# A change to a kernel

A Trainium2 kernel in Tile for eight cores. Each change is traced through the code before it is run; then its result is given, and at the end why.

## The inputs

From the reference program:

~~~python
D_MODEL = 2048
BATCH = 1
SEQ = 512
DEPTH = 1
CHUNK = 64
HEAD_DIM = 64
EPS = 1e-5
A_Q_HEADS = 16
A_KV_HEADS = 4
A_GROUP = A_Q_HEADS // A_KV_HEADS
A_WINDOW = 128
A_PREV_CHUNKS = A_WINDOW // CHUNK - 1
A_WIDTH = A_Q_HEADS * HEAD_DIM
A_KV_WIDTH = A_KV_HEADS * HEAD_DIM
B_HEADS = 16
B_PREV_CHUNKS = 8
B_REL_CLIP = 256
B_WIDTH = B_HEADS * HEAD_DIM
IN_WIDTH = A_WIDTH + 2 * A_KV_WIDTH + 3 * B_WIDTH
D_FF = 4 * D_MODEL
NEG_INF = -1e30
kernel_name = "gated_chunk_hybrid_swa_relbias_encoder"
_drawn_inputs = setup_float32
def setup_float32(seed: int = 0) -> dict:
    key = jax.random.key(0)
    ks = jax.random.split(key, 16)
    f32 = jnp.float32
    def w(k, shape, fan_in):
        return jax.random.normal(k, shape, f32) * (fan_in ** -0.5)
    return {
        "x": jax.random.normal(ks[0], (BATCH, SEQ, D_MODEL), f32),
        "norm_mix_g": 1.0 + 0.05 * jax.random.normal(ks[1], (DEPTH, D_MODEL), f32),
        "w_in": w(ks[2], (DEPTH, D_MODEL, IN_WIDTH), D_MODEL),
        "a_sinks": 0.5 * jax.random.normal(ks[3], (DEPTH, A_KV_HEADS, A_GROUP), f32),
        "b_rel_bias": 0.1 * jax.random.normal(ks[4], (DEPTH, B_HEADS, 2 * B_REL_CLIP + 1), f32),
        "w_branch_a": w(ks[5], (DEPTH, A_WIDTH, D_MODEL), A_WIDTH),
        "w_branch_b": w(ks[6], (DEPTH, B_WIDTH, D_MODEL), B_WIDTH),
        "w_gate": w(ks[7], (DEPTH, D_MODEL, 2 * D_MODEL), D_MODEL),
        "w_out": w(ks[8], (DEPTH, D_MODEL, D_MODEL), D_MODEL),
        "norm_mlp_g": 1.0 + 0.05 * jax.random.normal(ks[9], (DEPTH, D_MODEL), f32),
        "w_mlp_in": w(ks[10], (DEPTH, D_MODEL, D_FF), D_MODEL),
        "w_mlp_out": w(ks[11], (DEPTH, D_FF, D_MODEL), D_FF),
        "norm_final_g": 1.0 + 0.05 * jax.random.normal(ks[12], (D_MODEL,), f32),
    }
def setup_float32(seed=0):
    import zlib
    import numpy as np
    out = dict(_drawn_inputs(seed))
    spreads = {}
    factors = {'norm_mix_g': 4.055, 'a_sinks': 52.776, 'b_rel_bias': 8.0, 'norm_mlp_g': 2.921}
    for name, (base, spread) in spreads.items():
        noise = np.random.default_rng([zlib.crc32(name.encode()), seed]).standard_normal(out[name].shape)
        drawn = base * np.exp(spread * noise) if base else spread * noise
        out[name] = __import__('jax').numpy.asarray(drawn.astype(out[name].dtype))
    for name, factor in factors.items():
        out[name] = (out[name] * factor).astype(out[name].dtype)
    return out
def setup_inputs():
    return {k: jnp.asarray(v).astype(jnp.bfloat16) for k, v in setup_float32(0).items()}
~~~

## The kernel

This version passes the check below.

~~~python
import numpy as np
import concourse.bass as bass
import concourse.tile as tile
from concourse import mybir
dt = mybir.dt
BF, F32 = dt.bfloat16, dt.float32
AF = mybir.ActivationFunctionType
OP = mybir.AluOpType
AX = mybir.AxisListType
ALL = ("core_a", "core_b", "hbm")
NEG = -1.0e30
EPS = 1e-5
def input_shard_spec():
    return {
        "x": (None, ALL, None),
        "b_rel_bias": (None, ALL, None),
        "w_branch_a": (None, None, ALL),
        "w_branch_b": (None, None, ALL),
        "w_out": (None, None, ALL),
        "norm_mlp_g": (None, ALL),
        "w_mlp_in": (None, None, ALL),
        "w_mlp_out": (None, ALL, None),
    }
def _consts():
    import ml_dtypes
    p = np.arange(128)[:, None]
    q = np.arange(128)[None, :]
    j = np.arange(256)[None, :]
    ident = (p == q).astype(np.float32)
    pair = (p % 64 == q % 64).astype(np.float32)
    grp = (p % 16 == q % 16).astype(np.float32)
    dist = np.abs(p - j + 128).astype(np.float32)
    lo = np.where(p < 64, 64, 128)
    mask = np.where((j >= lo) & (j < lo + 128), 0.0, NEG).astype(np.float32)
    flip = (p + q == 127).astype(np.float32)
    c = np.concatenate([ident, pair, grp, dist, mask, flip], axis=1)
    slopes = (2.0 ** (-8.0 * np.arange(1, 17) / 16)).astype(np.float32)
    return c.astype(ml_dtypes.bfloat16), -slopes.reshape(1, 16)
def kernel(tc, ins, outs):
    nc = tc.nc
    out = outs[0]
    G = [list(range(8))]
    cnp, snp = _consts()
    c_dram = nc.inline_tensor(cnp, name="kconsts")
    s_dram = nc.inline_tensor(snp, name="kslopes")
    rext_d = nc.dram_tensor("rext_scratch", [2, 640], BF)
    x = ins["x"][0]
    w_in = ins["w_in"][0]
    w_gate = ins["w_gate"][0]
    from contextlib import ExitStack
    with ExitStack() as es:
        wp = es.enter_context(tc.sbuf_pool(name="wp", bufs=1))
        cp = es.enter_context(tc.sbuf_pool(name="cp", bufs=1))
        ap_ = es.enter_context(tc.sbuf_pool(name="actp", bufs=1))
        ps = es.enter_context(tc.psum_pool(name="ps", bufs=1))
        early = ExitStack()
        ep = early.enter_context(tc.sbuf_pool(name="ep", bufs=1))
        PE, SP, POOL = mybir.EngineType.PE, mybir.EngineType.SP, mybir.EngineType.Pool
        es.enter_context(tc.manual_schedule(engines={PE, SP, POOL}))
        def acc(shape, dtype=F32):
            return ps.tile(shape, dtype, name="bank", tag="bank", bufs=8)
        SYNC = mybir.DependencyInfo(mybir.DependencyClass.Sync, mybir.DependencyReason.DATA)
        paced = []
        def paced_load(dst, src, lag=2):
            d = nc.sync.dma_start(out=dst, in_=src)
            if len(paced) >= lag:
                tc.add_manual_dep(d.ins, paced[-lag].ins.name, SYNC, reason="pace")
            paced.append(d)
        xown = ep.tile([128, 1024], BF, name="xown")
        nc.sync.dma_start(out=xown[0:64], in_=x[:, 0:1024])
        nc.scalar.dma_start(out=xown[64:128], in_=x[:, 1024:2048])
        cst = cp.tile([128, 1024], BF, name="cst")
        nc.sync.dma_start(out=cst[:, 0:384], in_=c_dram[:, 0:384])
        pid = nc.partition_id()
        ident = cst[:, 0:128]
        grow = cp.tile([18, 128], BF, name="grow")
        nc.gpsimd.dma_start(out=grow[0:16], in_=ins["norm_mix_g"].rearrange("o (k p) -> (o k) p", p=128))
        nc.gpsimd.dma_start(out=grow[16:18], in_=ins["norm_mlp_g"].rearrange("o (k p) -> (o k) p", p=128))
        kvo = (pid // 2) * 64
        col = [(0, kvo + 1024, 64), (64, kvo + 1280, 64), (128, pid * 128, 128), (256, pid * 128 + 2560, 128),
               (384, pid * 128 + 1536, 128), (512, pid * 128 + 3584, 128)]
        wv = w_in.rearrange("(s j p) c -> j p s c", s=4, j=4, p=128)
        win = []
        for j in range(4):
            w = ep.tile([128, 4, 640], BF, name=f"win{j}")
            for (d0, s0, n) in col:
                nc.sync.dma_start(out=w[:, :, d0:d0 + n], in_=wv[j][:, :, bass.ds(s0, n)])
            win.append(w)
            if j == 0:
                tab = ep.tile([2, 513], BF, name="tab")
                nc.sync.dma_start(out=tab[:], in_=ins["b_rel_bias"][0])
            if j == 1:
                nc.sync.dma_start(out=cst[:, 384:1024], in_=c_dram[:, 384:1024])
        slope = cp.tile([128, 2], F32, name="slope")
        nc.sync.dma_start(out=slope[:], in_=s_dram[:, bass.ds(pid * 2, 2)].to_broadcast([128, 2]))
        sink_b = cp.tile([128, 2], BF, name="sink_b")
        nc.sync.dma_start(out=sink_b[:], in_=ins["a_sinks"].rearrange("o a b -> o (a b)")[:, bass.ds(pid * 2, 2)].to_broadcast([128, 2]))
        wg = wp.tile([128, 16, 2, 256], BF, name="wg")
        for ab in range(2):
            for hf in range(2):
                paced_load(wg[:, 8 * hf:8 * hf + 8, ab, :],
                           w_gate[1024 * hf:1024 * hf + 1024, bass.ds(pid * 256 + 2048 * ab, 256)].rearrange("(k p) c -> p k c", p=128))
        wbr = wp.tile([128, 2, 8, 256], BF, name="wbr")
        paced_load(wbr[:, 0], ins["w_branch_a"][0].rearrange("(k p) c -> p k c", p=128))
        paced_load(wbr[:, 1], ins["w_branch_b"][0].rearrange("(k p) c -> p k c", p=128))
        wo = wp.tile([128, 16, 256], BF, name="wo")
        for hf in range(2):
            paced_load(wo[:, 8 * hf:8 * hf + 8], ins["w_out"][0, 1024 * hf:1024 * hf + 1024].rearrange("(k p) c -> p k c", p=128))
        gf = cp.tile([128, 256], BF, name="gf")
        nc.sync.dma_start(out=gf[:], in_=ins["norm_final_g"].rearrange("(f o n) -> f o n", f=8, o=1).to_broadcast([8, 16, 256]))
        wmi = wp.tile([128, 16, 1024], BF, name="wmi")
        for kk in range(8):
            paced_load(wmi[:, 2 * kk:2 * kk + 2], ins["w_mlp_in"][0, 256 * kk:256 * kk + 256].rearrange("(k p) c -> p k c", p=128))
        wmo = wp.tile([128, 8, 2048], BF, name="wmo")
        for kk in range(8):
            paced_load(wmo[:, kk], ins["w_mlp_out"][0, 128 * kk:128 * kk + 128])
        rext = ep.tile([2, 640], BF, name="rext")
        nc.gpsimd.tensor_copy(rext[:, 0:256], tab[:, 512:513].to_broadcast([2, 256]))
        nc.gpsimd.tensor_copy(rext[:, 256:640], tab[:, 511:127:-1])
        nc.scalar.dma_start(out=rext_d[:, :], in_=rext[:])
        warm = ep.tile([128, 512], BF, name="warm")
        nc.vector.memset(warm[:], 0.0)
        tiny = cp.tile([128, 1], F32, name="tiny")
        nc.vector.memset(tiny[:], 1.0)
        epst = cp.tile([128, 1], F32, name="epst")
        nc.vector.memset(epst[:], EPS)
        nc.scalar.activation(tiny[:], tiny[:], AF.Sqrt)
        wps = acc([128, 512])
        for _ in range(9):
            nc.tensor.matmul(wps[:], lhsT=warm[:, 0:128], rhs=warm[:], start=True, stop=True)
        f32c = cp.tile([128, 256], F32, name="f32c")
        nc.vector.tensor_copy(f32c[:], cst[:, 128:384])
        pairm, grpm = f32c[:, 0:128], f32c[:, 128:256]
        ss2 = cp.tile([128, 2], F32, name="ss2")
        junk = ep.tile([128, 512], F32, name="junk")
        nc.scalar.activation(junk[:], xown[:, 0:512], AF.Square, accum_out=ss2[:, 0:1])
        junk2 = ep.tile([128, 512], F32, name="junk2")
        nc.vector.tensor_tensor_reduce(out=junk2[:], in0=xown[:, 512:1024], in1=xown[:, 512:1024], scale=1.0, scalar=0.0,
                                       op0=OP.mult, op1=OP.add, accum_out=ss2[:, 1:2])
        stp = acc([128, 1])
        for c in range(2):
            nc.tensor.matmul(stp[:], lhsT=pairm, rhs=ss2[:, c:c + 1], start=(c == 0), stop=(c == 1))
        rstd = cp.tile([128, 1], F32, name="rstd")
        nc.scalar.activation(rstd[:], stp[:], AF.Sqrt, scale=1.0 / 2048, bias=epst[:, 0:1])
        nc.vector.reciprocal(rstd[:], rstd[:])
        dhi = cp.tile([128, 128], BF, name="dhi")
        nc.vector.tensor_scalar_mul(dhi[:], ident, rstd[:, 0:1])
        dlo = cp.tile([128, 128], BF, name="dlo")
        nc.vector.scalar_tensor_tensor(out=dlo[:], in0=ident, scalar=rstd[:, 0:1], in1=dhi[:], op0=OP.mult, op1=OP.subtract)
        gps = acc([128, 18], BF)
        nc.tensor.transpose(gps[:], grow[:], ident[0:18, 0:18])
        gT = cp.tile([128, 4, 4], F32, name="gT")
        nc.vector.tensor_copy(gT[:], gps[:, 0:16].rearrange("p (s j) -> p j s", j=4))
        gm = cp.tile([128, 2], F32, name="gm")
        nc.vector.tensor_copy(gm[:], gps[:, 16:18])
        gmh = cp.tile([128, 2], F32, name="gmh")
        nc.vector.tensor_scalar_mul(gmh[:], gm[:], 0.5)
        xnT = [ap_.tile([128, 8, 4, 64], BF, name=f"xnT{j}", tag="ag", bufs=8) for j in range(4)]
        xo = []
        for j in range(4):
            tpx = acc([128, 2, 128])
            for b in range(2):
                xb = xown[:, 128 * (j + 4 * b):128 * (j + 4 * b) + 128]
                nc.tensor.matmul(tpx[:, b, :], lhsT=xb, rhs=dhi[:], start=True, stop=False)
                nc.tensor.matmul(tpx[:, b, :], lhsT=xb, rhs=dlo[:], start=False, stop=True)
            o = ep.tile([128, 4, 64], BF, name=f"xo{j}")
            nc.vector.tensor_tensor(o[:].rearrange("p (h b) t -> p h b t", h=2), tpx[:].rearrange("p b (h t) -> p h b t", h=2),
                                    gT[:, j].rearrange("p (h b) -> p h b", h=2).unsqueeze(3).to_broadcast([128, 2, 2, 64]), op=OP.mult)
            xo.append(o)
        with tc.collective(replica_groups=G, shared_outs=[t[:] for t in xnT], sems=4) as cc:
            for j in range(4):
                inc = cc.remote_dma_broadcast_einops(xnT[j][:], xo[j][:], remote_sem=cc.sems[j], repeat="R p k t -> S p R k t")
                cc.wait_inc(cc.sems[j], inc, acquire=[xnT[j][:]])
        def xn(k):
            return xnT[k % 4][:, :, k // 4, :]
        xrp = acc([128, 8, 128], BF)
        for b in range(8):
            nc.tensor.transpose(xrp[:, b, :], xown[:, 128 * b:128 * b + 128], ident)
        xrs = ep.tile([128, 2, 8, 64], BF, name="xrs")
        nc.scalar.copy(xrs[:], xrp[:].rearrange("p b (h t) -> p h b t", h=2))
        xT = cp.tile([128, 2, 512], BF, name="xT")
        xTv = xT[:].rearrange("p m (r t) -> p m r t", r=8)
        with tc.collective(replica_groups=G, shared_outs=[xT[:]], sems=1) as cc:
            inc = cc.remote_dma_broadcast_einops(xTv, xrs[:].rearrange("p h b t -> p (h b) t"), remote_sem=cc.sems[0],
                                                 rearrange="R p (S m) t -> S p m R t")
            cc.wait_inc(cc.sems[0], inc, acquire=[xT[:]])
        eb = cp.tile([128, 2, 512], BF, name="eb")
        hks = []
        for h in range(2):
            hk = ep.tile([128, 512], BF, name=f"hk{h}")
            nc.scalar.dma_start(out=hk[:], in_=bass.AP(rext_d, 640 * h, [[1, 128], [1, 512]]))
            hks.append(hk)
        def bias_tables():
            for h in range(2):
                ebp = acc([128, 512])
                nc.tensor.matmul(ebp[:], lhsT=cst[:, 896:1024], rhs=hks[h][:], start=True, stop=True)
                nc.scalar.copy(eb[:, h, :], ebp[:])
            nc.gpsimd.memset(eb[0:64, :, 448:512], NEG)
        ea = cp.tile([128, 2, 256], F32, name="ea")
        for h in range(2):
            nc.vector.scalar_tensor_tensor(out=ea[:, h, :], in0=cst[:, 384:640], scalar=slope[:, h:h + 1], in1=cst[:, 640:896],
                                           op0=OP.mult, op1=OP.add)
        sink = cp.tile([128, 2], F32, name="sink")
        nc.vector.tensor_copy(sink[:], sink_b[:])
        qa = cp.tile([128, 2, 512], BF, name="qa")
        qb = cp.tile([128, 2, 512], BF, name="qb")
        ka = cp.tile([128, 512], BF, name="ka")
        kb = cp.tile([128, 2, 512], BF, name="kb")
        vaT = ep.tile([128, 512], BF, name="vaT")
        vbT = ep.tile([128, 512], BF, name="vbT")
        accs = [acc([128, 512]) for _ in range(5)]
        for j in range(4):
            wj = win[j]
            for m in range(5):
                for k in range(4):
                    nc.tensor.matmul(accs[m][:], lhsT=wj[:, k, 128 * m:128 * m + 128],
                                     rhs=xnT[j][:, :, k, :], start=(j == 0 and k == 0), stop=(j == 3 and k == 3))
            if j == 2:
                bias_tables()
        pkv, pqa, pkb, pqb, pvb = accs
        def dup(dst, src, e0, e1):
            e0(dst[0:64], src)
            e1(dst[64:128], src)
        def act_mul(o, i):
            nc.scalar.mul(o, i, 0.125)
        def dve_mul(o, i):
            nc.vector.tensor_scalar_mul(o, i, 0.125)
        def split(dst, src):
            nc.scalar.copy(dst[0:64], src)
            nc.vector.tensor_tensor(dst[64:128], src, dst[0:64], op=OP.subtract)
        split(ka, pkv[0:64, :])
        nc.vector.tensor_copy(vaT[64:128, :], pkv[64:128, :])
        for h in range(2):
            dup(qa[:, h, :], pqa[64 * h:64 * h + 64, :], act_mul, dve_mul)
        for h in range(2):
            split(kb[:, h, :], pkb[64 * h:64 * h + 64, :])
        for h in range(2):
            dup(qb[:, h, :], pqb[64 * h:64 * h + 64, :], act_mul, dve_mul)
        nc.scalar.copy(vbT[:], pvb[:])
        va = cp.tile([128, 4, 64], BF, name="va")
        vb = cp.tile([128, 4, 128], BF, name="vb")
        vaTs, vbTs = vaT, vbT
        def v_transposes():
            tva = acc([128, 4, 64], BF)
            for t in range(4):
                nc.tensor.transpose(tva[:, t, :], vaTs[64:128, 128 * t:128 * t + 128], cst[64:128, 64:128])
            nc.vector.tensor_copy(va[:], tva[:])
            tvb = acc([128, 4, 128], BF)
            for t in range(4):
                nc.tensor.transpose(tvb[:, t, :], vbTs[:, 128 * t:128 * t + 128], ident)
            nc.scalar.copy(vb[:], tvb[:])
        xTg = cp.tile([128, 2, 512], F32, name="xTg")
        for m in range(2):
            nc.gpsimd.tensor_scalar_mul(xTg[:, m, :], xT[:, m, :], gm[:, m:m + 1])
        gate = ap_.tile([128, 2, 2, 512], BF, name="gate")
        def gate_steps():
            for m in range(2):
                for ab in range(2):
                    pg = acc([128, 512])
                    for k in range(16):
                        nc.tensor.matmul(pg[:], lhsT=wg[:, k, ab, 128 * m:128 * m + 128], rhs=xn(k), start=(k == 0), stop=(k == 15))
                        if k == 15:
                            nc.scalar.activation(gate[:, ab, m, :], pg[:], AF.Tanh, scale=0.5)
                        yield
        gs = gate_steps()
        def gates(n):
            for _ in range(n):
                next(gs, None)
        gates(3)
        v_transposes()
        early.close()
        att_stack = ExitStack()
        sp = att_stack.enter_context(tc.sbuf_pool(name="sp", bufs=2, reuse_waits="tile"))
        st = {}
        def scores(t):
            tok = slice(128 * t, 128 * t + 128)
            wa = 128 if t == 0 else 256
            wb = 128 * (t + 1)
            k0 = 128 * (t + 1) - wa
            mx = sp.tile([128, 4], F32, name="mx", bufs=4)
            sc = []
            for i in range(4):
                h = i % 2
                w = wa if i < 2 else wb
                q, e, ew = (qa, ea, 256) if i < 2 else (qb, eb, 512)
                rhs = ka[:, k0:k0 + w] if i < 2 else kb[:, h, 0:w]
                s_ps = acc([128, 512])
                nc.tensor.matmul(s_ps[:, 0:w], lhsT=q[:, h, tok], rhs=rhs, start=True, stop=True)
                s_sb = sp.tile([128, 512], F32, name="ssb", bufs=6)
                nc.vector.tensor_tensor_reduce(out=s_sb[:, 0:w], in0=s_ps[:, 0:w], in1=e[:, h, ew - w:ew], scale=1.0,
                                               scalar=sink[:, h:h + 1] if i < 2 else -3.0e38,
                                               op0=OP.add, op1=OP.max, accum_out=mx[:, i:i + 1])
                sc.append((s_sb, w))
            nm = sp.tile([128, 4], F32, name="nm", bufs=4)
            nc.vector.tensor_scalar_mul(nm[:], mx[:], -1.0)
            ds = sp.tile([128, 2], F32, name="dsink", bufs=4)
            nc.vector.tensor_tensor(ds[:], sink[:], nm[:, 0:2], op=OP.add)
            sm = sp.tile([128, 4], F32, name="sm", bufs=4)
            pbs = []
            for i in range(4):
                s_sb, w = sc[i]
                pb = sp.tile([128, 512], BF, name="pb", bufs=8)
                nc.scalar.activation(pb[:, 0:w], s_sb[:, 0:w], AF.Exp, bias=nm[:, i:i + 1], accum_out=sm[:, i:i + 1])
                pbs.append((pb, w // 128))
            esk = sp.tile([128, 2], F32, name="esk", bufs=4)
            nc.scalar.activation(esk[:], ds[:], AF.Exp)
            nc.vector.tensor_tensor(sm[:, 0:2], sm[:, 0:2], esk[:], op=OP.add)
            rinv = sp.tile([128, 4], F32, name="rinv", bufs=4)
            nc.vector.reciprocal(rinv[:], sm[:])
            st[t] = dict(pb=pbs, rinv=rinv, pT={})
        def ptrans(t, i):
            pb, nb = st[t]["pb"][i]
            pT_ps = acc([128, 4, 128], BF)
            for b in range(nb):
                nc.tensor.transpose(pT_ps[:, b, :], pb[:, 128 * b:128 * b + 128], ident)
            pT = sp.tile([128, 4, 128], BF, name="pT", bufs=6)
            if i % 2 == 0:
                nc.vector.tensor_copy(pT[:, 0:nb, :], pT_ps[:, 0:nb, :])
            else:
                nc.scalar.copy(pT[:, 0:nb, :], pT_ps[:, 0:nb, :])
            st[t]["pT"][i] = pT
        def pv(t, i):
            if i == 0:
                st[t]["o"] = acc([128, 4, 64])
            o_ps, nb, h = st[t]["o"], st[t]["pb"][i][1], i % 2
            for b in range(nb):
                kt = t + 1 - nb + b
                v = va[:, kt, :] if i < 2 else vb[:, kt, 64 * h:64 * h + 64]
                nc.tensor.matmul(o_ps[:, i, :], lhsT=st[t]["pT"][i][:, b, :], rhs=v, start=(b == 0), stop=(b == nb - 1))
            if i == 3:
                o_sb = sp.tile([128, 4, 64], BF, name="o_sb")
                nc.vector.tensor_tensor(o_sb[:], o_ps[:], st[t]["rinv"][:].unsqueeze(2).to_broadcast([128, 4, 64]), op=OP.mult)
                st[t]["osb"] = o_sb
        attT = [ap_.tile([128, 8, 2, 128], BF, name=f"attT{t}", tag="ag", bufs=8) for t in range(4)]
        aos = [cp.tile([128, 2, 128], BF, name=f"ao{t}") for t in range(4)]
        def otrans(t):
            tpo = acc([128, 2, 128], BF)
            for b in range(2):
                nc.tensor.transpose(tpo[:, b, :], st[t]["osb"][:, 2 * b:2 * b + 2, :].rearrange("p a d -> p (a d)"), ident)
            nc.vector.tensor_copy(aos[t][:], tpo[:])
        def send(cc, j, dst, src, repeat):
            inc = cc.remote_dma_broadcast_einops(dst, src, remote_sem=cc.sems[j], repeat=repeat)
            cc.wait_inc(cc.sems[j], inc, acquire=[dst])
        AGP = "R p m t -> S p R m t"
        scores(0)
        gates(4)
        scores(1)
        gates(2)
        with tc.collective(replica_groups=G, shared_outs=[a[:] for a in attT], sems=4) as cc:
            for t in range(4):
                ptrans(t, 0)
                ptrans(t, 1)
                gates(3)
                pv(t, 0)
                ptrans(t, 2)
                gates(3)
                pv(t, 1)
                ptrans(t, 3)
                gates(3)
                pv(t, 2)
                gates(1)
                pv(t, 3)
                if t < 2:
                    scores(t + 2)
                gates(3)
                otrans(t)
                send(cc, t, attT[t][:], aos[t][:], AGP)
        gates(64)
        att_stack.close()
        sp = es.enter_context(tc.sbuf_pool(name="sp2", bufs=2, reuse_waits="tile"))
        mgT = [ap_.tile([128, 8, 2, 128], BF, name=f"mgT{t}", tag="ag", bufs=8) for t in range(4)]
        with tc.collective(replica_groups=G, shared_outs=[a[:] for a in mgT], sems=4) as cc:
            for t in range(4):
                yp = acc([128, 2, 2, 128])
                for ab in range(2):
                    for m in range(2):
                        for r in range(8):
                            nc.tensor.matmul(yp[:, ab, m, :], lhsT=wbr[:, ab, r, 128 * m:128 * m + 128],
                                             rhs=attT[t][:, r, ab, :], start=(r == 0), stop=(r == 7))
                gy = sp.tile([128, 2, 2, 128], F32, name="gy")
                for ab in range(2):
                    nc.vector.scalar_tensor_tensor(out=gy[:, ab], in0=gate[:, ab, :, 128 * t:128 * t + 128], scalar=1.0,
                                                   in1=yp[:, ab], op0=OP.add, op1=OP.mult)
                mo = cp.tile([128, 2, 128], BF, name=f"mo{t}")
                nc.vector.tensor_tensor(mo[:], gy[:, 0], gy[:, 1], op=OP.add)
                send(cc, t, mgT[t][:], mo[:], AGP)
        hgT = [ap_.tile([128, 8, 2, 128], BF, name=f"hgT{t}", tag="ag", bufs=8) for t in range(4)]
        hsend = cp.tile([128, 4, 256], BF, name="hsend")
        hbs = {}
        def htrans(t):
            tph = acc([128, 2, 128], BF)
            for m in range(2):
                nc.tensor.transpose(tph[:, m, :], hbs[t][:, m, :], ident)
            nc.scalar.copy(hsend[:, t, :].rearrange("p (m c) -> p m c", m=2), tph[:])
        with tc.collective(replica_groups=G, shared_outs=[a[:] for a in hgT], sems=4) as cc:
            for t in range(4):
                tok = slice(128 * t, 128 * t + 128)
                hp = acc([128, 2, 128])
                for m in range(2):
                    for k in range(16):
                        nc.tensor.matmul(hp[:, m, :], lhsT=wo[:, k, 128 * m:128 * m + 128], rhs=mgT[t][:, k // 2, k % 2, :],
                                         start=(k == 0), stop=(k == 15))
                if t > 0:
                    htrans(t - 1)
                ho = cp.tile([128, 2, 128], BF, name=f"ho{t}")
                for m in range(2):
                    nc.vector.scalar_tensor_tensor(out=ho[:, m, :], in0=hp[:, m, :], scalar=gmh[:, m:m + 1], in1=xTg[:, m, tok],
                                                   op0=OP.mult, op1=OP.add)
                hb = sp.tile([128, 2, 128], BF, name="hb")
                nc.vector.scalar_tensor_tensor(out=hb[:], in0=hp[:], scalar=0.5, in1=xT[:, :, tok], op0=OP.mult, op1=OP.add)
                hbs[t] = hb
                send(cc, t, hgT[t][:], ho[:], AGP)
        hown = cp.tile([128, 4, 256], BF, name="hown")
        hss = cp.tile([128, 4], F32, name="hss")
        r2 = cp.tile([128, 4], F32, name="r2")
        uTs = {}
        def mlp_in(t):
            uT = sp.tile([128, 8, 128], BF, name="uT")
            for hf in range(2):
                up = acc([128, 4, 128])
                for mm in range(4):
                    m = 4 * hf + mm
                    for k in range(16):
                        nc.tensor.matmul(up[:, mm, :], lhsT=wmi[:, k, 128 * m:128 * m + 128], rhs=hgT[t][:, k // 2, k % 2, :],
                                         start=(k == 0), stop=(k == 15))
                ur = sp.tile([128, 4, 128], F32, name="ur")
                nc.scalar.activation(ur[:], up[:], AF.Relu)
                nc.vector.tensor_tensor(uT[:, 4 * hf:4 * hf + 4, :], ur[:], ur[:], op=OP.mult)
            uTs[t] = uT
        def own_h():
            with tc.collective(replica_groups=G, shared_outs=[hown[:]], sems=1) as cc:
                inc = cc.remote_dma_broadcast_einops(hown[:], hsend[:], remote_sem=cc.sems[0], rearrange="R (S p) t n -> S (R p) t n")
                cc.wait_inc(cc.sems[0], inc, acquire=[hown[:]])
            for t in range(4):
                jk = sp.tile([128, 256], F32, name="jk")
                nc.scalar.activation(jk[:], hown[:, t, :], AF.Square, accum_out=hss[:, t:t + 1])
        def own_r2():
            hsp = acc([128, 4])
            nc.tensor.matmul(hsp[:], lhsT=grpm, rhs=hss[:], start=True, stop=True)
            nc.vector.tensor_scalar(out=r2[:], in0=hsp[:], scalar1=1.0 / 2048, scalar2=EPS, op0=OP.mult, op1=OP.add)
            nc.vector.reciprocal(r2[:], r2[:])
        fins = {}
        def reduce_scatter(red, part, f):
            with tc.collective(replica_groups=G, shared_outs=[red], shared_ins=[part], sems=1, stream="rs") as cc:
                inc = cc.remote_dma_broadcast_einops(red, part, remote_sem=cc.sems[0],
                                                     reduce="R (S p) (f n) -> S (f p) n", op=OP.add, sizes={"p": 16, "f": f})
                cc.wait_inc(cc.sems[0], inc, acquire=[red], acquire_for_writing=[part])
        def mlp_out(t, mid=None):
            uT = uTs[t]
            red = sp.tile([128, 256], BF, name="red")
            part = sp.tile([128, 2048], BF, name="part")
            for n in range(4):
                yp = acc([128, 512])
                for k in range(8):
                    nc.tensor.matmul(yp[:], lhsT=uT[:, k, :], rhs=wmo[:, k, 512 * n:512 * n + 512], start=(k == 0), stop=(k == 7))
                if n % 2 == 0:
                    nc.scalar.copy(part[:, 512 * n:512 * n + 512], yp[:])
                else:
                    nc.vector.tensor_copy(part[:, 512 * n:512 * n + 512], yp[:])
                if mid is not None and n == 2:
                    mid()
                if t == 3:
                    reduce_scatter(red[32 * n:32 * n + 32, :], part[:, 512 * n:512 * n + 512], 2)
            if t < 3:
                reduce_scatter(red[:], part[:], 8)
            hf_ = sp.tile([128, 256], F32, name="hfin")
            nc.vector.scalar_tensor_tensor(out=hf_[:], in0=red[:], scalar=r2[:, t:t + 1], in1=hown[:, t, :], op0=OP.mult, op1=OP.add)
            jk = sp.tile([128, 256], F32, name="jk")
            fs = sp.tile([128, 1], F32, name="fs")
            nc.scalar.activation(jk[:], hf_[:], AF.Square, accum_out=fs[:])
            fins[t] = (hf_, fs)
        fos = {}
        def fin_norm(t):
            hf_, fs = fins[t]
            fp_ = acc([128, 1])
            nc.tensor.matmul(fp_[:], lhsT=grpm, rhs=fs[:], start=True, stop=True)
            fr = sp.tile([128, 1], F32, name="fr")
            nc.scalar.activation(fr[:], fp_[:], AF.Sqrt, scale=1.0 / 2048, bias=epst[:, 0:1])
            nc.vector.reciprocal(fr[:], fr[:])
            fo = sp.tile([128, 256], BF, name="fo")
            nc.vector.scalar_tensor_tensor(out=fo[:], in0=hf_[:], scalar=fr[:, 0:1], in1=gf[:], op0=OP.mult, op1=OP.mult)
            fos[t] = fo
        def fin_send(t):
            fin = sp.tile([128, 8, 256], BF, name="fin")
            with tc.collective(replica_groups=G, shared_outs=[fin[:]], sems=1, stream="fin") as cc:
                inc = cc.remote_dma_broadcast_einops(fin[:], fos[t][:], remote_sem=cc.sems[0], repeat="R (f p) n -> S (p f) R n", sizes={"f": 8})
                cc.wait_inc(cc.sems[0], inc, acquire=[fin[:]])
            nc.sync.dma_start(out=out[0, 128 * t:128 * t + 128, :].rearrange("(r p) (f n) -> (p f) r n", r=8, f=8), in_=fin[:])
        mlp_in(0)
        htrans(3)
        own_h()
        sq = sp.tile([128, 1], F32, name="sq")
        nc.scalar.activation(sq[:], hss[:, 3:4], AF.Sqrt)
        mlp_in(1)
        mlp_out(0, own_r2)
        mlp_in(2)
        mlp_out(1)
        fin_norm(0)
        fin_send(0)
        mlp_in(3)
        mlp_out(2, lambda: fin_norm(1))
        fin_send(1)
        mlp_out(3, lambda: fin_norm(2))
        fin_send(2)
        fin_norm(3)
        fin_send(3)
~~~

## The check

Each version is built for the chip and then run in the instruction-level simulator with its race detector on. The run must end, and the outputs must be finite and agree with the reference within bounds. A version can fail by a data race, a semaphore race, a deadlock, NaN or inf, wrong values, a read of memory that it has not written, or a refusal by the build. The simulator fills memory that was never written with NaN and refuses most reads of bytes that still belong to an earlier tile. Tile gives a tile its slot at its first write; tiles of one tag take their slots in the order in which the code first writes them, while other ready work may be reordered; a deadlock over slots is found when the kernel is built. The race detector takes semaphore waits and drains, with what follows from them, as order. Queue order serves between TensorE's matmuls and transposes, except in the row-tile case below; on another engine it does not order a compute instruction's write after an earlier compute instruction's read, whatever the distance. It also counts as data races, when nothing orders them, two engines on one PSUM bank and 32-partition quadrant, reads included; two matmuls from different row tiles of one tiling mode into one bank and quadrant; and two Pool instructions in which different Q7 cores both read or both write the same 16 partitions, the cores being counted from each operand's start partition. A wait on an engine's compute instruction covers its earlier compute instructions. Most reads of SBUF or PSUM bytes last written under another tensor's name are refused, padding included.

## Change 1, to the kernel above

~~~diff
--- before.py
+++ after.py
@@ -80,44 +80,16 @@
         col = [(0, kvo + 1024, 64), (64, kvo + 1280, 64), (128, pid * 128, 128), (256, pid * 128 + 2560, 128),
                (384, pid * 128 + 1536, 128), (512, pid * 128 + 3584, 128)]
         wv = w_in.rearrange("(s j p) c -> j p s c", s=4, j=4, p=128)
-        win = []
-        for j in range(4):
-            w = ep.tile([128, 4, 640], BF, name=f"win{j}")
-            for (d0, s0, n) in col:
-                nc.sync.dma_start(out=w[:, :, d0:d0 + n], in_=wv[j][:, :, bass.ds(s0, n)])
-            win.append(w)
-            if j == 0:
-                tab = ep.tile([2, 513], BF, name="tab")
-                nc.sync.dma_start(out=tab[:], in_=ins["b_rel_bias"][0])
-            if j == 1:
-                nc.sync.dma_start(out=cst[:, 384:1024], in_=c_dram[:, 384:1024])
-        slope = cp.tile([128, 2], F32, name="slope")
-        nc.sync.dma_start(out=slope[:], in_=s_dram[:, bass.ds(pid * 2, 2)].to_broadcast([128, 2]))
-        sink_b = cp.tile([128, 2], BF, name="sink_b")
-        nc.sync.dma_start(out=sink_b[:], in_=ins["a_sinks"].rearrange("o a b -> o (a b)")[:, bass.ds(pid * 2, 2)].to_broadcast([128, 2]))
-        wg = wp.tile([128, 16, 2, 256], BF, name="wg")
-        for ab in range(2):
-            for hf in range(2):
-                paced_load(wg[:, 8 * hf:8 * hf + 8, ab, :],
-                           w_gate[1024 * hf:1024 * hf + 1024, bass.ds(pid * 256 + 2048 * ab, 256)].rearrange("(k p) c -> p k c", p=128))
-        wbr = wp.tile([128, 2, 8, 256], BF, name="wbr")
-        paced_load(wbr[:, 0], ins["w_branch_a"][0].rearrange("(k p) c -> p k c", p=128))
-        paced_load(wbr[:, 1], ins["w_branch_b"][0].rearrange("(k p) c -> p k c", p=128))
-        wo = wp.tile([128, 16, 256], BF, name="wo")
-        for hf in range(2):
-            paced_load(wo[:, 8 * hf:8 * hf + 8], ins["w_out"][0, 1024 * hf:1024 * hf + 1024].rearrange("(k p) c -> p k c", p=128))
-        gf = cp.tile([128, 256], BF, name="gf")
-        nc.sync.dma_start(out=gf[:], in_=ins["norm_final_g"].rearrange("(f o n) -> f o n", f=8, o=1).to_broadcast([8, 16, 256]))
-        wmi = wp.tile([128, 16, 1024], BF, name="wmi")
-        for kk in range(8):
-            paced_load(wmi[:, 2 * kk:2 * kk + 2], ins["w_mlp_in"][0, 256 * kk:256 * kk + 256].rearrange("(k p) c -> p k c", p=128))
-        wmo = wp.tile([128, 8, 2048], BF, name="wmo")
-        for kk in range(8):
-            paced_load(wmo[:, kk], ins["w_mlp_out"][0, 128 * kk:128 * kk + 128])
-        rext = ep.tile([2, 640], BF, name="rext")
-        nc.gpsimd.tensor_copy(rext[:, 0:256], tab[:, 512:513].to_broadcast([2, 256]))
-        nc.gpsimd.tensor_copy(rext[:, 256:640], tab[:, 511:127:-1])
-        nc.scalar.dma_start(out=rext_d[:, :], in_=rext[:])
+        win = [ep.tile([128, 4, 640], BF, name=f"win{j}") for j in range(4)]
+        tab = ep.tile([2, 513], BF, name="tab")
+        def load_win(j, a, b):
+            for (d0, s0, n) in col[a:b]:
+                d = nc.sync.dma_start(out=win[j][:, :, d0:d0 + n], in_=wv[j][:, :, bass.ds(s0, n)])
+                if gate_ins:
+                    tc.add_manual_dep(d.ins, gate_ins[0], SYNC, reason="pace")
+        gate_ins = []
+        load_win(0, 0, 6)
+        load_win(1, 0, 3)
         warm = ep.tile([128, 512], BF, name="warm")
         nc.vector.memset(warm[:], 0.0)
         tiny = cp.tile([128, 1], F32, name="tiny")
@@ -126,7 +98,7 @@
         nc.vector.memset(epst[:], EPS)
         nc.scalar.activation(tiny[:], tiny[:], AF.Sqrt)
         wps = acc([128, 512])
-        for _ in range(9):
+        for _ in range(7):
             nc.tensor.matmul(wps[:], lhsT=warm[:, 0:128], rhs=warm[:], start=True, stop=True)
         f32c = cp.tile([128, 256], F32, name="f32c")
         nc.vector.tensor_copy(f32c[:], cst[:, 128:384])
@@ -156,23 +128,55 @@
         gmh = cp.tile([128, 2], F32, name="gmh")
         nc.vector.tensor_scalar_mul(gmh[:], gm[:], 0.5)
         xnT = [ap_.tile([128, 8, 4, 64], BF, name=f"xnT{j}", tag="ag", bufs=8) for j in range(4)]
-        xo = []
-        for j in range(4):
-            tpx = acc([128, 2, 128])
-            for b in range(2):
-                xb = xown[:, 128 * (j + 4 * b):128 * (j + 4 * b) + 128]
-                nc.tensor.matmul(tpx[:, b, :], lhsT=xb, rhs=dhi[:], start=True, stop=False)
-                nc.tensor.matmul(tpx[:, b, :], lhsT=xb, rhs=dlo[:], start=False, stop=True)
-            o = ep.tile([128, 4, 64], BF, name=f"xo{j}")
-            nc.vector.tensor_tensor(o[:].rearrange("p (h b) t -> p h b t", h=2), tpx[:].rearrange("p b (h t) -> p h b t", h=2),
-                                    gT[:, j].rearrange("p (h b) -> p h b", h=2).unsqueeze(3).to_broadcast([128, 2, 2, 64]), op=OP.mult)
-            xo.append(o)
         with tc.collective(replica_groups=G, shared_outs=[t[:] for t in xnT], sems=4) as cc:
             for j in range(4):
-                inc = cc.remote_dma_broadcast_einops(xnT[j][:], xo[j][:], remote_sem=cc.sems[j], repeat="R p k t -> S p R k t")
+                tpx = acc([128, 2, 128])
+                for b in range(2):
+                    xb = xown[:, 128 * (j + 4 * b):128 * (j + 4 * b) + 128]
+                    nc.tensor.matmul(tpx[:, b, :], lhsT=xb, rhs=dhi[:], start=True, stop=False)
+                    nc.tensor.matmul(tpx[:, b, :], lhsT=xb, rhs=dlo[:], start=False, stop=True)
+                o = ep.tile([128, 4, 64], BF, name=f"xo{j}")
+                last = nc.vector.tensor_tensor(o[:].rearrange("p (h b) t -> p h b t", h=2), tpx[:].rearrange("p b (h t) -> p h b t", h=2),
+                                        gT[:, j].rearrange("p (h b) -> p h b", h=2).unsqueeze(3).to_broadcast([128, 2, 2, 64]), op=OP.mult)
+                inc = cc.remote_dma_broadcast_einops(xnT[j][:], o[:], remote_sem=cc.sems[j], repeat="R p k t -> S p R k t")
                 cc.wait_inc(cc.sems[j], inc, acquire=[xnT[j][:]])
+        gate_ins.append(last.ins.name)
+        for _ in range(6):
+            nc.tensor.matmul(wps[:], lhsT=warm[:, 0:128], rhs=warm[:], start=True, stop=True)
+        nc.sync.dma_start(out=tab[:], in_=ins["b_rel_bias"][0])
+        load_win(1, 3, 6)
+        nc.sync.dma_start(out=cst[:, 384:1024], in_=c_dram[:, 384:1024])
+        load_win(2, 0, 6)
+        load_win(3, 0, 6)
+        slope = cp.tile([128, 2], F32, name="slope")
+        nc.sync.dma_start(out=slope[:], in_=s_dram[:, bass.ds(pid * 2, 2)].to_broadcast([128, 2]))
+        sink_b = cp.tile([128, 2], BF, name="sink_b")
+        nc.sync.dma_start(out=sink_b[:], in_=ins["a_sinks"].rearrange("o a b -> o (a b)")[:, bass.ds(pid * 2, 2)].to_broadcast([128, 2]))
+        wg = wp.tile([128, 16, 2, 256], BF, name="wg")
+        for ab in range(2):
+            for hf in range(2):
+                paced_load(wg[:, 8 * hf:8 * hf + 8, ab, :],
+                           w_gate[1024 * hf:1024 * hf + 1024, bass.ds(pid * 256 + 2048 * ab, 256)].rearrange("(k p) c -> p k c", p=128))
+        wbr = wp.tile([128, 2, 8, 256], BF, name="wbr")
+        paced_load(wbr[:, 0], ins["w_branch_a"][0].rearrange("(k p) c -> p k c", p=128))
+        paced_load(wbr[:, 1], ins["w_branch_b"][0].rearrange("(k p) c -> p k c", p=128))
+        wo = wp.tile([128, 16, 256], BF, name="wo")
+        for hf in range(2):
+            paced_load(wo[:, 8 * hf:8 * hf + 8], ins["w_out"][0, 1024 * hf:1024 * hf + 1024].rearrange("(k p) c -> p k c", p=128))
+        gf = cp.tile([128, 256], BF, name="gf")
+        nc.sync.dma_start(out=gf[:], in_=ins["norm_final_g"].rearrange("(f o n) -> f o n", f=8, o=1).to_broadcast([8, 16, 256]))
+        wmi = wp.tile([128, 16, 1024], BF, name="wmi")
+        for kk in range(8):
+            paced_load(wmi[:, 2 * kk:2 * kk + 2], ins["w_mlp_in"][0, 256 * kk:256 * kk + 256].rearrange("(k p) c -> p k c", p=128))
+        wmo = wp.tile([128, 8, 2048], BF, name="wmo")
+        for kk in range(8):
+            paced_load(wmo[:, kk], ins["w_mlp_out"][0, 128 * kk:128 * kk + 128])
         def xn(k):
             return xnT[k % 4][:, :, k // 4, :]
+        rext = ep.tile([2, 640], BF, name="rext")
+        nc.vector.tensor_copy(rext[:, 0:256], tab[:, 512:513].to_broadcast([2, 256]))
+        nc.vector.tensor_copy(rext[:, 256:640], tab[:, 511:127:-1])
+        nc.scalar.dma_start(out=rext_d[:, :], in_=rext[:])
         xrp = acc([128, 8, 128], BF)
         for b in range(8):
             nc.tensor.transpose(xrp[:, b, :], xown[:, 128 * b:128 * b + 128], ident)
@@ -414,9 +418,11 @@
         hss = cp.tile([128, 4], F32, name="hss")
         r2 = cp.tile([128, 4], F32, name="r2")
         uTs = {}
-        def mlp_in(t):
+        def mlp_in(t, mid=None):
             uT = sp.tile([128, 8, 128], BF, name="uT")
             for hf in range(2):
+                if mid is not None and hf == 1:
+                    mid()
                 up = acc([128, 4, 128])
                 for mm in range(4):
                     m = 4 * hf + mm
@@ -440,8 +446,8 @@
             nc.vector.tensor_scalar(out=r2[:], in0=hsp[:], scalar1=1.0 / 2048, scalar2=EPS, op0=OP.mult, op1=OP.add)
             nc.vector.reciprocal(r2[:], r2[:])
         fins = {}
-        def reduce_scatter(red, part, f):
-            with tc.collective(replica_groups=G, shared_outs=[red], shared_ins=[part], sems=1, stream="rs") as cc:
+        def reduce_scatter(red, part, f, stream="rs"):
+            with tc.collective(replica_groups=G, shared_outs=[red], shared_ins=[part], sems=1, stream=stream) as cc:
                 inc = cc.remote_dma_broadcast_einops(red, part, remote_sem=cc.sems[0],
                                                      reduce="R (S p) (f n) -> S (f p) n", op=OP.add, sizes={"p": 16, "f": f})
                 cc.wait_inc(cc.sems[0], inc, acquire=[red], acquire_for_writing=[part])
@@ -460,14 +466,16 @@
                 if mid is not None and n == 2:
                     mid()
                 if t == 3:
-                    reduce_scatter(red[32 * n:32 * n + 32, :], part[:, 512 * n:512 * n + 512], 2)
+                    reduce_scatter(red[32 * n:32 * n + 32, :], part[:, 512 * n:512 * n + 512], 2, f"rs{n}")
+                    if n == 2:
+                        fin_send(2)
             if t < 3:
                 reduce_scatter(red[:], part[:], 8)
             hf_ = sp.tile([128, 256], F32, name="hfin")
             nc.vector.scalar_tensor_tensor(out=hf_[:], in0=red[:], scalar=r2[:, t:t + 1], in1=hown[:, t, :], op0=OP.mult, op1=OP.add)
             jk = sp.tile([128, 256], F32, name="jk")
             fs = sp.tile([128, 1], F32, name="fs")
-            nc.scalar.activation(jk[:], hf_[:], AF.Square, accum_out=fs[:])
+            nc.vector.tensor_tensor_reduce(out=jk[:], in0=hf_[:], in1=hf_[:], scale=1.0, scalar=0.0, op0=OP.mult, op1=OP.add, accum_out=fs[:])
             fins[t] = (hf_, fs)
         fos = {}
         def fin_norm(t):
@@ -492,15 +500,14 @@
         sq = sp.tile([128, 1], F32, name="sq")
         nc.scalar.activation(sq[:], hss[:, 3:4], AF.Sqrt)
         mlp_in(1)
-        mlp_out(0, own_r2)
-        mlp_in(2)
+        mlp_out(0)
+        mlp_in(2, own_r2)
         mlp_out(1)
         fin_norm(0)
         fin_send(0)
-        mlp_in(3)
-        mlp_out(2, lambda: fin_norm(1))
+        mlp_in(3, lambda: fin_norm(1))
         fin_send(1)
+        mlp_out(2)
         mlp_out(3, lambda: fin_norm(2))
-        fin_send(2)
         fin_norm(3)
         fin_send(3)
~~~

### Trace

1. The hunks in order.
 - Loads: the `win` loop becomes `load_win(j, a, b)`. Slices issued once `gate_ins` is filled get a Sync dependency. The loads of `tab`, `cst[:, 384:1024]`, `slope`, `sink_b`, `wg` to `wmo` move below the first collective.
 - Warm-up: 9 matmuls on `wps` become 7, with 6 more after the collective (tag `bank`, 8 slots).
 - Normalised x: the `tpx`/`xo` computation moves inside the `xnT` collective. The last vector instruction gives `gate_ins[0]`.
 - `rext`: two copies move from `nc.gpsimd` to `nc.vector`, after the load of `tab`.
 - `mlp_in` gains `mid`, called at `hf == 1`.
 - `reduce_scatter` gains `stream`; t = 3 uses `rs0` to `rs3`, and `fin_send(2)` is called at n = 2.
 - The sum of squares into `fs` moves from ScalarE to VectorE.
 - Tail: `own_r2` moves from `mlp_out(0, ...)` to `mlp_in(2, ...)`, and `fin_norm(1)` moves into `mlp_in(3, ...)`.

2. `load_win` coverage. `col` has six entries with destinations 0–64, 64–128, 128–256, 256–384, 384–512 and 512–640. `load_win(0, 0, 6)` fills win0. `load_win(1, 0, 3)` writes 0–256 of win1 and `load_win(1, 3, 6)` writes 256–640. `load_win(2, 0, 6)` and `load_win(3, 0, 6)` fill the others. The first reader is `lhsT=wj[:, k, 128 * m:128 * m + 128]`, traced later, so every column has a writer under its own tile's name.

3. Can the pacing edge close a cycle? `gate_ins` is empty for win0 and for win1's first three slices. Later slices on SP wait for `last`, the multiply for j = 3. That instruction needs `tpx` (from `xown`, `dhi`, `dlo`) and `gT` (from `grow`, on the Pool queue). `dhi` needs `ident` in `cst[:, 0:384]` and `rstd`, which comes from `xown` and `f32c`. The SP loads of `xown[0:64]` and `cst[:, 0:384]` are issued before any gated load, and `xown[64:128]` goes out on the scalar queue. Nothing `last` needs stands behind a gated load, so there is no cycle here.

4. Moved readers. `rext` now reads `tab[:, 512:513]` and `tab[:, 511:127:-1]` after `nc.sync.dma_start(out=tab[:], ...)`, so the edge is recorded. 256 + 384 columns fill the 640 of `rext`, and 511 down to 128 is 384 elements. VectorE may read and write SBUF bf16; the step of −1 is an element step along the row. The `rext_d` store stands before the `hk` loads, as before. `cst[:, 384:1024]` is first read by `bias_tables` and `ea`, both traced after its load. `slope` and `sink_b` are read by `ea` and `sink`, also later.

5. Does the longer life of `wps` jam the `bank` tag? First writes run `wps` (1), `stp` (2), `gps` (3), `tpx` (4 to 7), then the six added matmuls on `wps`, then `xrp` (8). Eight slots hold eight tiles. The ninth is the first of `accs`, or `ebp` later, and by then `stp`, `gps` and `wps` have had their last access earlier in program order. PE is in manual order, so the added matmuls precede any such first write. Each has `start=True`, nothing reads `wps`, and TensorE order covers write after write. No jam follows.

6. The x collective. Each trip j writes `tpx`, then `o`, then sends `o` to `xnT[j]`. The names `xo0` to `xo3` are distinct, so no slot is reused under a send still in flight. The only change is interleaving; the semaphore per j stays `cc.sems[j]`. `manual_schedule` lists `POOL`, so Pool issues the sends in the order written.

7. `fs` on VectorE: `tensor_tensor_reduce(out=jk[:], in0=hf_[:], in1=hf_[:], ..., accum_out=fs[:])`. All operands are SBUF fp32 over 128 partitions, the same form as `junk2`. Both inputs start in the same quadrant, and the result is the sum of squares ScalarE produced. This is legal.

8. The tail, run by hand. Old order: `mlp_out(0, own_r2)` called `own_r2` at n = 2, inside the loop, before the `hfin` instruction. New order: `mlp_in(0)`, `htrans(3)`, `own_h()`, `sq`, `mlp_in(1)`, `mlp_out(0)`, `mlp_in(2, own_r2)`. Is anything in `mlp_out(0)` a reader of `r2`? After the loop and the scatter it has `nc.vector.scalar_tensor_tensor(out=hf_[:], in0=red[:], scalar=r2[:, t:t + 1], ...)`, executed directly in the call rather than stored for later. With t = 0 it reads `r2[:, 0:1]`.

9. Who writes `r2` before that? The only writers are `nc.vector.tensor_scalar(out=r2[:], ...)` and `nc.vector.reciprocal(r2[:], r2[:])`, both in `own_r2`. `mid` is None in the new `mlp_out(0)`, so `own_r2` first runs in `mlp_in(2, own_r2)` at hf = 1, after `mlp_out(0)` has been traced in full. `r2` is declared by `cp.tile([128, 4], F32, name="r2")` with no memset, and it has a name of its own.

10. Could the scheduler still place the write first? VectorE is not among the manual engines, so reordering of ready work is possible. But dependencies follow trace order: the read at t = 0 precedes the write in the trace, so the pair is a write after a read, and `own_r2` is held behind the reader. No schedule supplies the value. The first trip therefore reads 128 words per core that no instruction has written; t = 1, 2 and 3 read after the write and are sound.

11. The remaining places. `mlp_in(3, lambda: fin_norm(1))` runs after `mlp_out(1)` set `fins[1]`, and `fin_send(1)` follows. `fin_norm(2)` runs at n = 2 of `mlp_out(3)`, after `mlp_out(2)`, and `fin_send(2)` comes after it in the same trip, so `fos[2]` exists. `hfin` and `fs` for t = 3 take the slots of t = 1, whose last readers are in `fin_norm(1)`, already traced. `fo` and `fin` for t = 2 reuse the slots of t = 0 after `fin_send(0)`. For t = 3 the scatters cover `red` rows 0–32, 32–64, 64–96 and 96–128, with 512 columns of `part` each, disjoint. Whether four stream names are admitted is decided by builder code not printed.

12. Weighing. One fault is certain on every schedule: `r2[:, 0:1]` is read in `mlp_out(0)` before its only writer. It is met when VectorE reaches the first `hfin`. Were the read let through, NaN fill would spread to `hfin` and output rows 0–127, but the read itself comes first. A builder that rejects a read from a tile with no write yet would be the other form of the same fault. The forecast is a failure by a read of unwritten memory.

Verdict before the run: it reads memory that it has not written, or goes out of bounds (chance of passing: 3 in 100).

### Result

The version read memory that it had not written, or went out of bounds.

~~~text
concourse.bass_interp.WorkerFailure: Worker process crashed during simulation: 4 (exit code 1), 5 (exit code 1), 6 (exit code 1)
Worker 4 raised RuntimeError: Attempt to read data for sbuf tensor r2_1172 (id: 172) accessed memory that's uninitialized
(The other workers' errors are in this exception's `raised`, and on stderr.)
~~~

## Trying a fix

Steps 8 to 10 found this: workers 4 and 5 died, and worker 4 names r2_1172, the tile read as `r2[:, 0:1]`. A repair must trace `own_r2` after `own_h()` and before the first `hfin`; `mlp_out(0, own_r2)` does, at n = 2.

~~~diff
--- before.py
+++ after.py
@@ -501,6 +501,6 @@
         nc.scalar.activation(sq[:], hss[:, 3:4], AF.Sqrt)
         mlp_in(1)
-        mlp_out(0)
-        mlp_in(2, own_r2)
+        mlp_out(0, own_r2)
+        mlp_in(2)
         mlp_out(1)
         fin_norm(0)
~~~

`own_r2` writes all four columns of `r2` at n = 2, before any `hfin` reads one, and `hss` is complete by then. Its `hsp` takes one more `bank` slot at the place where the passing kernel took it. The risk left is a fault hidden behind the crash: the streams `rs0` to `rs3`, the `fin_send(2)` between them, or a race in the earlier loads. Slots of `hfin`, `fs` and `fo` still come free in trace order. Chance of passing: 83 in 100.

The patched version passed the check.

The run confirms that `own_r2` at n = 2 of `mlp_out(0)` gives the first `hfin` its value, and that no second fault stops the patched version, which was not run on a chip. The patch cures the fault. The message of the failed run lists three crashed workers, 4, 5 and 6, not only 4 and 5; the printed error is that of worker 4. The patch gives up one part of the change, the move of `own_r2` into `mlp_in(2, own_r2)`. By the code, `mlp_in(1, own_r2)` would also serve, since it follows `own_h()`; no run tried it. The hunks kept passed together, none tested alone.

## Why change 1 failed

Dependencies follow trace order: a write traced after a read is ordered behind it and cannot supply its value. The rule comes from the order of the code. Before the change, `mid()` ran inside the loop of `mlp_out(0, own_r2)`, ahead of the `hfin` instruction of the same call.

A chip would be harmed too (not run): VectorE would multiply `red` by leftover SBUF bytes, so output rows 0 to 127 would depend on them. Only the NaN fill and the refusal belong to the simulator.

The trace in hindsight. The forecast before the run was right. Steps 8 and 9 decided it, and they hold; step 10 correctly rules out rescue by reordering. Recounted: 256 + 384 columns of `rext`, eight `bank` tiles through `xrp`, 128 words of `r2[:, 0:1]`.

The result settles step 12's doubt: the build accepted the kernel and the simulator refused the read. Step 11 left the four stream names to unprinted code. The patched version keeps `rs0` to `rs3` and passes, so the build admits them, and no second fault was met.

To carry over. When a callback that fills a shared tile moves to a later call, list every read of that tile in the calls it now follows, including instructions at the end of the function that used to run it. A reader traced before its only writer gets no value from scheduling.
